# A change to a kernel

A Trainium2 kernel in raw Bass. Each change is traced through the code before it is run; then its result is given, and at the end why.

## The inputs

From the reference program:

~~~python
D_MODEL = 1024
BATCH = 1
SEQ = 256
DEPTH = 2
N_A_LAYERS = DEPTH // 2
N_B_LAYERS = DEPTH - N_A_LAYERS
HEAD_DIM = 64
RWKV_HEADS = D_MODEL // HEAD_DIM
DECAY_LORA = 64
AAA_LORA = 64
GATE_LORA = 160
ATTN_HEADS = D_MODEL // HEAD_DIM
KV_HEADS = 4
GROUP = ATTN_HEADS // KV_HEADS
WINDOW = 128
BLOCK = 128
D_FF = 2816
CONV_WIDTH = 3
RMS_EPS = 1e-6
GN_EPS = 64e-5
NEG_INF = -1e30
N_MIXERS = 2
CHUNK = 128
GMLP_WIDTH = 2 * D_MODEL
GMLP_GROUPS = 8
GMLP_GROUP_DIM = GMLP_WIDTH // GMLP_GROUPS
FOX_HEAD_DIM = 64
FOX_HEADS = D_MODEL // FOX_HEAD_DIM
FOX_WIDTH = FOX_HEADS * FOX_HEAD_DIM
Q_BLOCK = 128
D_FF_2 = 4 * D_MODEL
N_GMLP = (DEPTH + 1) // 2
N_FOX = DEPTH // 2
LN_EPS = 1e-5
_drawn_inputs = setup_inputs
def setup_inputs(seed=0):
    out = dict(first_inputs(seed))
    for name, value in second_inputs(seed + 1).items():
        if name != "x":
            out[name + "_2"] = value
    return out
def setup_inputs(seed=0):
    import zlib
    import numpy as np
    out = dict(_drawn_inputs(seed))
    spreads = {}
    factors = {'w_decay1': 8.0,
     'w_decay2': 8.0,
     'sinks': 5.565,
     'conv_b': 3.408,
     'gmlp_ln_g_2': 8.0,
     'gmlp_ln_b_2': 8.0,
     'fox_q_g_2': 30.947,
     'fox_k_g_2': 33.54,
     'mix_norm_g_2': 5.824,
     'mlp_norm_g_2': 3.805}
    for name, (base, spread) in spreads.items():
        noise = np.random.default_rng([zlib.crc32(name.encode()), seed]).standard_normal(out[name].shape)
        drawn = base * np.exp(spread * noise) if base else spread * noise
        out[name] = __import__('jax').numpy.asarray(drawn.astype(out[name].dtype))
    for name, factor in factors.items():
        out[name] = (out[name] * factor).astype(out[name].dtype)
    return out
~~~

## The kernel

This version passes the check below. Parts that the changes do not touch are left out, as marked.

~~~python
from contextlib import ExitStack
import concourse.bass as bass
from concourse import mybir
ACT = mybir.ActivationFunctionType
ALU = mybir.AluOpType
F32 = mybir.dt.float32
F32R = mybir.dt.float32r
AXX = mybir.AxisListType.X
P = 128
T = 256
NT = T // P
D = 1024
NF = D // P
H = 16
HD = 64
# ... lines 16 to 23 left out
V_NORM, V_MU, V_KVG, V_FQ, V_FK = 0, 64, 200, 208, 209
V_W0, V_A0, V_KK, V_KA, V_RK, V_MIX, V_MLP = 128, 136, 144, 152, 160, 168, 184
V_CW, V_CB, V_SPARE = 256, 520, 608
S_R, S_K, S_A, S_W, S_H, S_X, S_MA, S_MB = 0, 2048, 4096, 6144, 8192, 10248, 12296, 14344
# ... lines 28 to 30 left out
AT_S, AT_PT, AT_ST = 12288, 13440, 14208
# ... lines 32 to 35 left out
def weight_stream(A):
    slots, at = [], {}
    def u(w, c):
        return ("U", w, c)
# ... lines 40 to 42 left out
        at[name] = len(slots)
# ... lines 44 to 62 left out
        w, wd = A["w_up"][l], A["w_down"][l]
        phase(f"ffn{l}", skewed([[u(w, 256 * p), u(w, FF1 + 256 * p)] for p in range(NP1)],
                                [d(wd, 256 * p) for p in range(NP1)]))
    ffn(0)
    phase("kvd", [("DK", A["w_kv"], 512 * g) for g in range(2)])
    phase("q", [u(A["w_q"][0], 256 * q) for q in range(4)])
    phase("ao", [d(A["w_o_attn"][0], 256 * q) for q in range(4)])
    ffn(1)
    gin = A["gmlp_w_in_2"][0]
    phase("gv", [d(gin, 256 * q, 2048 + 1024 * h) for h in range(2) for q in range(4)])
    phase("gu", [u(gin, 256 * p) for p in range(NPG)])
    phase("gd", [d(A["gmlp_w_out_2"][0], 256 * p) for p in range(NPG)])
    def mlp(l):
        phase(f"mlp{l}", skewed([[u(A["mlp_w1_2"][l], 256 * p)] for p in range(NP2)],
                                [d(A["mlp_w2_2"][l], 256 * p) for p in range(NP2)]))
    mlp(0)
    fin = A["fox_w_in_2"][0]
    phase("fk", [d(fin, 256 * q, 1024) for q in range(4)])
    phase("fq", [d(fin, 256 * q) for q in range(4)])
    phase("fg", [d(fin, 256 * q, 3072) for q in range(4)])
    phase("fv", [d(fin, 256 * q, 2048) for q in range(4)])
    phase("fo", [d(A["fox_w_out_2"][0], 256 * q) for q in range(4)])
    mlp(1)
    return slots, at
def core_stages():
    def prepare(n):
        both = [0, 1]
        def st(name, gs=both):
            return [(name, n, g) for g in gs]
        return (st("sb") + st("ad") + st("sk", [0]) + st("a2") + st("sk", [1]) + st("tok") +
                [x for g in both for x in st("x1", [g]) + st("a4", [g])] +
                [x for g in both for x in st("x2", [g]) + st("a8", [g])] + st("rv") + st("yk") +
# ... lines 95 to 112 stand in the diff
    special = [n for n, s in enumerate(slots) if s[0] in ("L1A", "L1G", "L2", "G2")]
    def unit0(n):
        return 2 * (n - sum(s < n for s in special))
    unit_slot = [(n, j) for n in range(len(slots)) if n not in special for j in range(2)]
    stages = core_stages()
    stage_no = {s: k for k, s in enumerate(stages)}
    with ExitStack() as ctx:
        def sb(name, shape, dt=F32):
            return ctx.enter_context(nc.sbuf_tensor(name, shape, dt))
        def sem(name):
            return ctx.enter_context(nc.semaphore(name))
        x_sb = sb("x_sb", [P, NT, D])
        xs = sb("xs", [P, NT, D])
        raw = sb("raw", [P, RAW, 2048])
        uhi = sb("uhi", [P, RING, 1024], F32R)
        ulo = sb("ulo", [P, RING, 1024], F32R)
        xn_hi = sb("xn_hi", [P, NF, T], F32R)
        xn_lo = sb("xn_lo", [P, NF, T], F32R)
        xm_hi = sb("xm_hi", [P, NF, T], F32R)
        xm_lo = sb("xm_lo", [P, NF, T], F32R)
        sc_ = sb("scratch", [P, SCRATCH])
        gb = sb("gb", [P, 3, D])
        vec = sb("vec", [P, 640])
        ident = sb("ident", [P, P])
        ones = sb("ones", [P, P])
        bones = sb("bones", [P, P])
        causal = sb("causal", [P, P])
        tm = sb("tm", [P, 5, HD])
        stat = sb("stat", [P, 48])
        epsc = sb("epsc", [P, 4])
        lh = sb("lh", [P, T])
        tg = sb("tg", [P, 2, T])
        sm = sb("sm", [P, 128])
        ps = ctx.enter_context(nc.psum_tensor("ps", [P, 4096], F32))
        def S(off, n=2048):
            return sc_[:, off:off + n]
        def bank(b, n=512, off=0):
            return ps[:, 512 * b + off:512 * b + off + n]
        def acc(tok, half=None, base=0):
# ... lines 152 to 166 left out
        eS = sm[:, 80:104].rearrange("p (f c) -> p f c", c=3)
        omka = sm[:, 104:112]
        fqs = stat[:, 40:41]
        YG = S(S_R).rearrange("p (n c) -> p n c", c=D)
        S0 = S(S_W, 512).rearrange("p (f i) -> p f i", i=HD)
        def by_head(ap):
            return ap.rearrange("p (h i) -> p h i", i=HD)
        def by_pair(ap):
            return ap.rearrange("p (j u i) -> p j u i", u=2, i=HD)
        CORE_SLOT = {"Ad": 0, "A4": 0, "Xn": 0, "AdT": 1, "A4T": 1, "L": 1, "A2": 2, "A8": 2, "LT": 2,
                     "A2T": 3, "A8I": 3, "L2T": 3, "X": 4, "Z1": 4, "AoT": 5, "Z": 6}
        def core_buf(g, name):
            s = CORE_SLOT[name]
            return by_head(raw[:, (at["v"] + 2 * g + s // 4) % RAW, 512 * (s % 4):512 * (s % 4) + 512])
        def core_keys():
            return gb[:, 0:2, :].rearrange("p g (h k t) -> p g h k t", k=2, t=HD)
        def ra_view(u, jt, c):
            v = sc_[64 * u:64 * u + 64, 0:16384].rearrange("p (a b) -> p a b", b=8192)
            return v[:, :, T * jt + c.start:T * jt + c.stop]
        def core_kept(n, g, name):
            if n:
                v = f3(S(S_A if name == "ArbT" else S_K))[:, 4 * g:4 * g + 4, 0:P]
                return v.rearrange("p j (u t) -> p j u t", t=HD)
            r = S(S_W + 512 * (g + 1), 512) if name == "TT" else                 raw[:, (at["v"] + 2 * g + 1) % RAW, 1536:2048]
            return r.rearrange("p (j u t) -> p j u t", u=2, t=HD)
        def core_u(n):
            return S(S_X + 1024 * n, 1024)
        def core_tok(n, k):
            return S(S_X + 2048 + 2048 * n + 1024 * k, 1024)
        CORE_MM = {"ad": (("AdT", None),), "a2": (("AdT", "Ad"), ("Ad", "AdT")), "x1": (("A2", "X"),),
                   "a4": (("A2T", "A2"), ("A2", "A2T")), "x2": (("A4", "X"),), "a8": (("A4T", "A4"),),
                   "x3": (("A8", "X"),), "xn": (("X", "A8I"),), "l": (("Xn", "AoT"), ("AoT", "Xn")),
                   "l2": (("L", "LT"),), "z1": (("LT", "Z"),), "z2": (("L2T", "Z1"),)}
        CORE_NEED = {"ad": ["sb"], "a2": ["ad"], "x1": ["a2"], "a4": ["a2"], "x2": ["a4", "x1"], "a8": ["a4"],
                     "x3": ["a8", "x2"], "xn": ["x2"], "l": ["xn"], "l2": ["l"], "z1": ["l", "x3"],
                     "z2": ["l2", "z1"], "rv": ["sk"], "yk": ["sk"]}
        CORE_BANKS = {"sb": 2, "sk": 2, "a2": 2, "a4": 2, "l": 2, "tok": 2, "rs": 2, "y": 0, "ys": 0, "yk": 0}
# ... lines 204 to 209 stand in the diff
                turn += 1
                ring_total[b] += 1
                ring_bank[k].append(b)
                ring_use[k].append(ring_total[b])
        head_cols = xs[:, 0, 0:P].rearrange("p (f h) -> p f h", h=H)
        head_rows = xs[0:H, 1, :].rearrange("p (f c) -> p f c", c=P)
        def swa_kz(g, u):
            return S(W_KZ).rearrange("p (g u t) -> p g u t", u=2, t=T)[:, g, u, :]
        def fox_z(off):
            return S(off, 4096).rearrange("p (f u t) -> p f u t", u=2, t=T)
        def att_P(h):
            return S(AT_S + 384 * (h % 3), 384)
        def att_PT(h):
            return S(AT_PT + 384 * (h % 2), 384)
        def hid(buf, k):
            return buf[:, 2 * k:2 * k + 2, :]
        def ffn_buf(q):
            return 2 if q == NP1 - 1 else q % 2
        landed = [sem(f"landed{i}") for i in range(RAW)]
        hi_done = sem("hi_done")
        lo_done = sem("lo_done")
        unit_done = sem("unit_done")
        x_in = [sem(f"x_in{n}") for n in range(NT)]
        gains_in = sem("gains_in")
        consts_in = sem("consts_in")
        gb_in = [sem(f"gb_in{i}") for i in range(3)]
        built = sem("built")
        heads_built = sem("heads_built")
        pool_step = sem("pool_step")
        vec_ps = sem("vec_ps")
        vec_done = sem("vec_done")
        x_ready = sem("x_ready")
# ... lines 242 to 275 left out
        core_ps = sem("core_ps")
        moved = [sem(f"moved{b}") for b in range(4)]
# ... lines 278 to 341 left out
        def kind(n):
            return "D" if slots[n][0] in ("D", "DK") else "U"
# ... lines 344 to 375 left out
        def mm(o, l, r, start, stop):
            return nc.tensor.matmul(o, l, r, start=start, stop=stop, skip_group_check=True)
        def u_unit(pe, m, o, mhi, mlo, i=None, first_split=None, split_done=xlo_done):
            u = 0 if i is None else 12 * i
            pe.wait_ge(lo_done, u + m + 1)
            for k in range(NF):
# ... lines 382 to 384 left out
                mm(o, wh, mhi[:, k, :], k == 0, False)
                mm(o, wh, mlo[:, k, :], False, False)
                last = mm(o, wl, mhi[:, k, :], False, k == NF - 1)
            return last.then_inc(unit_done, 1)
        def d_unit(pe, m, lhi, llo, first, final, i=None, base=0):
# ... lines 390 to 392 left out
            for tok in range(NT):
                t = slice(P * tok, P * tok + P)
                for half in range(2):
                    c = slice(512 * half, 512 * half + 512)
                    mm(acc(tok, half, base), lhi[:, t], wh[:, c], first, False)
                    mm(acc(tok, half, base), lhi[:, t], wl[:, c], False, False)
                for half in range(2):
                    c = slice(512 * half, 512 * half + 512)
                    last = mm(acc(tok, half, base), llo[:, t], wh[:, c], False, final)
            return last.then_inc(unit_done, 1)
        def d_last_pair(pe, m, lhi, llo, base=0):
            for tok in range(NT):
                t = slice(P * tok, P * tok + P)
                for j in range(2):
# ... lines 407 to 409 left out
                    for half in range(2):
                        c = slice(512 * half, 512 * half + 512)
                        mm(acc(tok, half, base), lhi[:, j, t], wh[:, c], False, False)
                        mm(acc(tok, half, base), lhi[:, j, t], wl[:, c], False, False)
                    for half in range(2):
                        c = slice(512 * half, 512 * half + 512)
                        last = mm(acc(tok, half, base), llo[:, j, t], wh[:, c], False, j == 1)
# ... lines 417 to 432 left out
        def _(sp):
            for n in range(NT):
                sp.dma_start(x_sb[:, n, :], A["x"][0][P * n:P * n + P, :]).then_inc(x_in[n], 16)
            def load(n, i=None):
                s = slots[n]
                if n >= RAW:
# ... lines 439 to 443 left out
                    if at["v"] <= o < at["v"] + 4:
                        sp.wait_ge(core_ps, len(stages))
# ... lines 446 to 450 left out
                if s[0] == "U":
# ... lines 452 to 502 left out
        def _(pool):
            steps = [0]
            def step(ins):
                steps[0] += 1
                ins.then_inc(pool_step, 1)
                pool.wait_ge(pool_step, steps[0])
# ... lines 509 to 554 left out
            for h in range(2):
                r = slice(64 * h, 64 * h + 64)
# ... lines 557 to 564 left out
            def row(dst, src, s):
                n = src.shape[-1]
                pool.dma_start(dst, src.to_broadcast([P, n])).then_inc(s, 16)
            g = A["norm_g"]
            pool.wait_ge(core_ps, stage_no[("yk", 1, 1)] + 1)
# ... lines 570 to 585 left out
            pool.dma_start(S(AT_SINK, H), A["sinks"][0:1, :].to_broadcast([P, H])).then_inc(aux_in, 16)
# ... lines 587 to 590 left out
            pool.dma_start(S(G_BS, 1024), A["gmlp_b_s_2"].rearrange("a g t -> a (g t)").to_broadcast([P, 1024]))\
                .then_inc(aux_in, 16)
            pool.dma_start(S(G_LG, 2048), A["gmlp_ln_g_2"][0:1, :].to_broadcast([P, 2048])).then_inc(aux_in, 16)
            pool.dma_start(S(G_LB, 2048), A["gmlp_ln_b_2"][0:1, :].to_broadcast([P, 2048])).then_inc(aux_in, 16)
# ... lines 595 to 622 left out
        def _(pe):
# ... lines 624 to 657 left out
            def head_sums(sq, b):
                for f in range(NF):
                    last = mm(bank(b, T)[0:H, :], head_cols[:, f, :], sq[:, f, :], f == 0, f == NF - 1)
                last.then_inc(fsum_ps, 1)
            def spread(row, b0, done):
                for b in range(4):
                    for t in range(2):
                        last = mm(bank(b0 + b, T, T * t), head_rows[:, 2 * b + t, :], row, True, True)
# ... lines 666 to 674 left out
            for j in range(2):
                for k in range(NF):
                    pe.wait_ge(lmix_done, NF * j + k + 1)
                    last = mm(bank(j, T)[64 * j:64 * j + 64, :], l1a[:, 128 * k + 64 * j:128 * k + 64 * j + 64],
# ... lines 679 to 685 left out
            for j in range(2):
                pe.wait_ge(lora_done, j + 1)
                for q in range(4):
                    pe.wait_ge(proj_done, 4 + 4 * j + q - 3)
                    for t in range(2):
                        f = 2 * q + t
                        hj = slice(64 * j, 64 * j + 64)
                        last = mm(bank(4 + q, T, T * t), l2[hj, P * f:P * f + P], lh[hj, :], True, True)
# ... lines 694 to 697 left out
            for c0, c1 in ((0, 128), (128, 160)):
                for k in range(NF):
                    last = mm(bank(2 + c0 // 128, T)[0:c1 - c0, :], l1g[:, 160 * k + c0:160 * k + c1],
# ... lines 701 to 707 left out
            def before_v(k):
# ... lines 709 to 711 left out
                if k == 3:
                    pe.wait_ge(krecip_done, 1)
                    spread(k_norm, 4, core_ps)
            d_gemm(pe, "v", xn_hi, xn_lo, before=before_v)
            pe.wait_ge(rk_done, 1)
            pe.wait_ge(moved[0], 1)
            rk = f3(S(S_W))
            for tok in range(NT):
                for f in range(NF):
                    last = mm(bank(4, 2, 16 * tok + 2 * f), rk[:, f, P * tok:P * tok + P], rks[:, f, :], True, True)
            last.then_inc(core_ps, 1)
            pe.wait_ge(ops_done, 1)
            pe.wait_ge(v_done, 2)
            def wait_moved(stage):
                k = stage_no[stage]
                for b, use in zip(ring_bank[k], ring_use[k]):
                    pe.wait_ge(moved[b], use)
            rt, kt_, bt, at_ = (f3(S(q)) for q in (S_R, S_K, S_A, S_H))
            a8_stages = [st for st in stages if st[0] == "a8"]
            def core(name, i, g):
                k = stage_no[(name, i, g)]
                for b, use in zip(ring_bank[k], ring_use[k]):
                    if use > 1:
                        pe.wait_ge(moved[b], use - 1)
                o = [bank(4 + b) for b in ring_bank[k]]
                halves = [slice(0, 64), slice(64, 128)]
                if name in CORE_NEED:
                    for r in CORE_NEED[name]:
                        wait_moved((r, i, g))
                if name in ("sb", "sk"):
                    for j in range(4):
                        jt = 4 * g + j
                        for h in range(2):
                            for u in range(2):
                                hh, c = (h + u) % 2, slice(128 * i + 64 * ((h + u) % 2), 128 * i + 64 * ((h + u) % 2) + 64)
                                last = mm(o[u][halves[hh], 128 * j:128 * j + 128],
                                          (bt if name == "sb" else kt_)[halves[u], jt, c], ra_view(u, jt, c), True, True)
                elif name in CORE_MM:
                    if name == "xn":
                        pe.wait_ge(a8i_done, a8_stages.index(("a8", i, g)) + 1)
                    for e in range(8):
                        for n, (l, r) in enumerate(CORE_MM[name]):
                            for hh in halves:
                                rhs = ident[hh, hh] if r is None else core_buf(g, r)[hh, e, :]
                                last = mm(o[n][hh, HD * e:HD * e + HD], core_buf(g, l)[hh, e, :], rhs, True, True)
                elif name in ("rv", "yk"):
                    for e in range(8):
                        head = 8 * g + e
                        for hh in halves:
                            oo = o[0][hh, HD * e:HD * e + HD] if name == "rv" else                                 bank(2 * i + e % 2)[hh, HD * (head // 2):HD * (head // 2) + HD]
                            last = mm(oo, core_keys()[hh, g, e, int(name == "rv"), :],
                                      xs[hh, i, HD * head:HD * head + HD], name == "rv" or head < 2,
                                      name == "rv")
                elif name == "tok":
                    for q in range(2):
                        for j in range(4):
                            last = nc.tensor.transpose(o[q][:, P * j:P * j + P],
                                                       (bt, kt_)[g][:, 4 * q + j, P * i:P * i + P], ident[:, :])
# ... lines 770 to 800 stand in the diff
                                V, U = xs[hh, n, hc], core_u(n)[hh, hc]
                                if name == "y":
                                    oo = bank(2 * n + u)[hh, HD * j:HD * j + HD]
# ... lines 804 to 811 stand in the diff
            pe.wait_ge(landed[special[3] % RAW], landed_at(special[3]))
            for b in range(4):
                pe.wait_ge(moved[b], ring_total[b])
            g2 = raw[:, special[3] % RAW, :]
            for tok in range(NT):
                for half in range(2):
                    o = bank(4 + 2 * tok + half)
                    mm(o, tg0[:, P * tok:P * tok + P], g2[:, 512 * half:512 * half + 512], True, False)
                    last = mm(o, tg1[0:32, P * tok:P * tok + P], g2[0:32, 1024 + 512 * half:1536 + 512 * half],
                              False, True)
                last.then_inc(gate_ps, 1)
            pe.wait_ge(y_done, 2)
            transposes(1, YG)
            def before_o(k):
                pe.wait_ge(xlo_done, 8 if k == NF - 2 else k + 1)
            d_gemm(pe, "o", xn_hi, xn_lo, base=4, by_token=True, before=before_o)
            def conv_ffn(l, split):
                m0, HP0 = unit0(at[f"ffn{l}"]), l * NP1
                def up(p, i=None):
                    k = 0 if i is None else 2 * i
                    m = m0 if p == 0 else m0 + 4 + 6 * (p - 1) if p < NP1 - 1 else m0 + 6 * NP1 - 10
                    for part in range(2):
                        if p >= 2:
                            pe.wait_ge(tap_done, 2 * k + 2 * (HP0 + p) - 3 + part)
                        for j in range(2):
                            u_unit(pe, m + 2 * part + j, bank(4 + 2 * (p % 2) + part, T, T * j),
                                   xn_hi, xn_lo, i, split if p == 0 and part == 0 and j == 0 else None)
                def down(q, i=None):
                    pe.wait_ge(hlo_done, (0 if i is None else 2 * i) + HP0 + q + 1)
                    m = m0 + 8 + 6 * q if q < NP1 - 3 else m0 + 6 * (NP1 - 1) + 2 * (q - NP1 + 3)
                    b = ffn_buf(q)
                    if q == NP1 - 1:
                        d_last_pair(pe, m, hid(xm_hi, b), hid(xm_lo, b))
# ... lines 845 to 865 left out
            for e in range(4):
# ... lines 867 to 869 left out
                for j in range(2):
                    k = 2 * e + j
                    for tok in range(NT):
                        t, o = slice(P * tok, P * tok + P), bank(4 + tok)
                        mm(o, xm_hi[:, k, t], wh[:, j, :], k == 0, False)
                        mm(o, xm_hi[:, k, t], wl[:, j, :], False, False)
                        last = mm(o, xm_lo[:, k, t], wh[:, j, :], False, k == NF - 1)
# ... lines 877 to 888 left out
            def attention(a, name, q, k, v):
# ... lines 890 to 899 left out
                for h in range(H + 3):
                    if h < H:
# ... lines 902 to 905 left out
                        mm(o[:, 0:128], qh[:, 0:128], kh[:, 0:128], True, True)
                        mm(o[:, 128:384], qh[:, 128:256], kh, True, True).then_inc(att_ps, 1)
# ... lines 908 to 916 left out
                    if h >= 3:
# ... lines 918 to 920 left out
                        mm(bank(o, 64, oc), pt[:, 0:128], v(0, g), True, True)
                        mm(bank(o + 1, 64, oc), pt[:, 128:256], v(0, g), True, False)
                        mm(bank(o + 1, 64, oc), pt[:, 256:384], v(1, g), False, True).then_inc(att_o, 1)
# ... lines 924 to 963 left out
            def spatial(p):
# ... lines 965 to 969 left out
                for j in range(2):
                    for n in range(NT):
                        last = mm(o[:, T * j + P * n:T * j + P * n + P], vg[:, n, (2 * p + j) * P:(2 * p + j + 1) * P],
# ... lines 973 to 1030 left out
            def forget_logits():
# ... lines 1032 to 1035 left out
                for k in range(NF):
                    last = mm(o, wf[:, k, :], f3(S(F_V))[:, k, :], k == 0, k == NF - 1)
# ... lines 1038 to 1073 left out
        def _(act):
# ... lines 1075 to 1080 left out
            def step(ins):
                steps[0] += 1
                ins.then_inc(act_step, 1)
                act.wait_ge(act_step, steps[0])
            A_ = nc.scalar.activation
# ... lines 1086 to 1091 left out
            def rms(n, tok):
                A_(xs[:, tok, :], x_sb[:, tok, :], ACT.Square, accum_out=stat[:, tok:tok + 1]).then_inc(sq_done, 1)
                act.wait_ge(sq_done, NT * n + tok + 1)
                A_(stat[:, 2 + tok:3 + tok], stat[:, tok:tok + 1], ACT.Sqrt, bias=epsc[:, 0:1], scale=1.0 / D)\
                    .then_inc(rms_done, 1)
            def out_rms(k, tok, base):
                n = NT * (NT * k + tok)
                s0, s1, s2 = (stat[:, c + tok:c + tok + 1] for c in (8, 28, 30))
                A_(S(1024 * tok, 512), acc(tok, 0, base), ACT.Square, scale=D ** -0.5, accum_out=s0).then_inc(hsq_done, 1)
# ... lines 1101 to 1103 left out
                A_(S(1024 * tok + 512, 512), acc(tok, 1, base), ACT.Square, scale=D ** -0.5, accum_out=s2)\
# ... lines 1105 to 1122 left out
            def split_x(s, e, g, dst=xn_hi):
                for b in range(4):
# ... lines 1125 to 1127 left out
                    for f in range(2):
                        src = bank(b, T, T * f)
                        sc = 1.0 if g is None else col(g + 2 * b + f)
                        A_(dst[:, 2 * b + f, :], src, ACT.Copy, scale=sc).then_inc(xhi_done, 1)
            def proj(name, dst, pairs=4, scale=1.0, func=ACT.Copy, between=None, squares=None,
                     square_cols=None, after=None):
                m0 = unit0(at[name])
                for q in range(pairs):
# ... lines 1136 to 1138 left out
                    last = A_(dst[:, 2 * q:2 * q + 2, :], o, func, scale=scale)
                    if square_cols is not None:
                        for t in range(2):
                            last = A_(squares[:, 2 * q + t, :], o[:, t, :], ACT.Square,
                                      scale=col(square_cols + 2 * q + t))
# ... lines 1144 to 1161 left out
            for b in range(4):
                act.wait_ge(tr_done, b + 1)
                for f in range(2):
                    A_(hT[:, 2 * b + f, 1:T + 1], bank(b, T, T * f), ACT.Copy,
                       scale=col(V_NORM + 2 * b + f)).then_inc(hT_done, 1)
# ... lines 1167 to 1193 left out
            def decays():
                act.wait_ge(dd_done, 1)
                A_(S(S_X), S(S_MA), ACT.Exp, scale=-KAPPA)
                A_(eS, eS, ACT.Exp, scale=-KAPPA)
                act.wait_ge(dd_done, 2)
                A_(S(S_MB), S(S_MB), ACT.Exp, scale=-KAPPA)
            def decays_back():
                step(A_(S(S_MA), S(S_MA), ACT.Exp, scale=KAPPA))
                act.sem_inc(ee_done, 1)
            def key_scale():
                act.wait_ge(proj_done, 12)
                for f in range(NF):
                    last = A_(f3(S(S_W))[:, f, :], f3(S(S_A))[:, f, :], ACT.Identity, scale=col(V_KA + f),
# ... lines 1207 to 1216 left out
            act.wait_ge(core_ps, 5)
            A_(sm[:, 16:48], bank(4, 32), ACT.Copy).then_inc(moved[0], 1)
# ... lines 1219 to 1221 left out
            for k, (name, i, g) in enumerate(stages):
                if name not in (*core_act, "rv", "tok", "u"):
                    continue
                act.wait_ge(core_ps, k + 1)
                for q, b in enumerate(ring_bank[k]):
                    o = bank(4 + b)
                    if name in core_act:
                        ins = A_(core_buf(g, core_act[name][q]), by_head(o), ACT.Copy)
                    elif name == "rv":
                        ins = A_(core_u(i)[:, 512 * g:512 * g + 512], o, ACT.Copy)
                    elif name == "tok":
                        ins = A_(core_tok(i, g)[:, 512 * q:512 * q + 512], o, ACT.Copy)
                    else:
                        hh = slice(64 * (i % 2), 64 * (i % 2) + 64)
                        ins = A_(core_u(i // 2)[hh, 512 * g:512 * g + 512], o[hh, :], ACT.Copy)
                    ins.then_inc(moved[b], 1)
            for c in range(NT):
# ... lines 1239 to 1241 left out
                A_(stat[:, 32:48], stat[:, 16:32], ACT.Sqrt, bias=epsc[:, 1:2], scale=1.0 / HD)\
# ... lines 1243 to 1247 left out
            def conv_ffn(l):
                m0, HP0 = unit0(at[f"ffn{l}"]), l * NP1
                caf = [S(C_A, 512).rearrange("p (f t) -> p f t", t=T), S(C_B, 512).rearrange("p (f t) -> p f t", t=T)]
                def taps(q, i=None):
# ... lines 1252 to 1254 left out
                    for part in range(2):
                        for t in range(2):
                            k = part * 22 + 2 * q + t
                            w = vec[:, bass.ds(V_CW + (3 * l + 2) * 44 + k + c, 1)]
                            last = A_(caf[part][:, t, :], bank(4 + 2 * (q % 2) + part, T, T * t), ACT.Copy, scale=w)
# ... lines 1260 to 1302 left out
            for tok in range(NT):
                k_tok = bank(4 + tok, 256).rearrange("p (g c) -> p g c", c=HD)
                A_(kdup[:, tok, :, :, :], k_tok.unsqueeze(2).to_broadcast([P, 4, 2, HD]), ACT.Copy)\
# ... lines 1306 to 1314 left out
            proj("q", f3(S(W_Q)), scale=SCALE, between=swa_keys)
            warm(ACT.Exp)
            def attention(a, name, fox):
                N0, m0 = 16 * a, unit0(at[name])
                st = S(AT_ST, 160).rearrange("p (h k) -> p h k", k=10)
# ... lines 1320 to 1324 left out
                for h in range(H):
                    act.wait_ge(att_nm, N0 + h + 1)
                    pt = att_P(h)
                    if not fox:
                        A_(st[:, h, 8:10], st[:, h, 2:4], ACT.Exp, bias=S(AT_SINK, H)[:, h:h + 1])
                    A_(pt[:, 0:128], pt[:, 0:128], ACT.Exp, bias=st[:, h, 2:3], accum_out=st[:, h, 4:5])
                    A_(pt[:, 128:384], pt[:, 128:384], ACT.Exp, bias=st[:, h, 3:4],
                       accum_out=st[:, h, 5:6]).then_inc(att_exp, 1)
# ... lines 1333 to 1361 left out
            A_(stat[:, 24:26], stat[:, 22:24], ACT.Sqrt, bias=epsc[:, 2:3], scale=1.0 / 2048).then_inc(gstd_done, 1)
# ... lines 1363 to 1416 left out
            def head_rms(which):
                act.wait_ge(fss_done, 2 * which + 2)
                o = 64 * which
                A_(sm[:, o + 32:o + 64], sm[:, o:o + 32], ACT.Sqrt, bias=epsc[:, 0:1], scale=1.0 / HD)\
                    .then_inc(frms_done, 1)
            def head_half(which, b0, dst, g):
                for b in range(4):
                    act.wait_ge(ft_ps, 4 * which + b + 1)
                    A_(fox_z(dst)[0:64, 2 * b:2 * b + 2, 0, :], f3(bank(b0 + b))[0:64], ACT.Copy, scale=g[0:64, :])\
# ... lines 1426 to 1445 left out
            step(A_(t1, t1, ACT.Exp, scale=-1.0))
# ... lines 1447 to 1463 left out
        def _(dve):
# ... lines 1465 to 1470 left out
            def step(ins):
                steps[0] += 1
                ins.then_inc(dve_step, 1)
                dve.wait_ge(dve_step, steps[0])
                return ins
            TT, TS, STT = nc.vector.tensor_tensor, nc.vector.tensor_scalar, nc.vector.scalar_tensor_tensor
# ... lines 1477 to 1484 left out
            def norm(n, nxt_units=None):
                for tok in range(NT):
                    dve.wait_ge(rms_done, NT * n + tok + 1)
                    step(nc.vector.reciprocal(stat[:, 4 + tok:5 + tok], stat[:, 2 + tok:3 + tok]))
                    for c in ((slice(0, D),), (slice(0, D // 2), slice(D // 2, D)))[tok]:
# ... lines 1490 to 1501 left out
            def out_norm(n, nxt_units, k, row, loads, base=0):
                dve.wait_ge(gb_in[row], 16 * loads)
                for tok, (s, v) in enumerate(((tok_ps, n), (unit_done, nxt_units))):
# ... lines 1505 to 1510 left out
                    STT(x_sb[:, tok, :], xs[:, tok, :], stat[:, 12 + tok:13 + tok], x_sb[:, tok, :], ALU.mult, ALU.add)\
                        .then_inc((x_tok, x_ready)[tok], 1)
            def add_out(n, nxt_units, base=0):
                for tok, (s, v) in enumerate(((tok_ps, n), (unit_done, nxt_units))):
                    dve.wait_ge(s, v)
                    TT(x_sb[:, tok, :], x_sb[:, tok, :], acc(tok, base=base), ALU.add)\
# ... lines 1517 to 1528 left out
            def mix(k, dst, done=None):
                for f in range(NF):
                    last = STT(f3(S(dst))[:, f, :], f3(S(S_X))[:, f, :], col(V_MU + 8 * k + f), hT[:, f, 1:T + 1],
                               ALU.mult, ALU.add)
# ... lines 1533 to 1565 left out
            TS(omka, vec[:, V_KA:V_KA + 8], -1.0, 1.0, ALU.mult, ALU.add)
# ... lines 1567 to 1570 left out
            for k in range(4 * NF):
                last = nc.vector.tensor_tensor_scan(G4[:, k, :], ones[:, 0:HD], S(S_W)[:, HD * k:HD * k + HD], 0.0,
                                                    ALU.mult, ALU.add)
# ... lines 1574 to 1577 left out
            step(TT(eS, gend[:, :, 0:3], gmid[:, :, 0:3], ALU.subtract))
            TT(eS, eS, gmid[:, :, 1:4], ALU.add)
# ... lines 1580 to 1582 left out
            TT(S(S_MA).rearrange("p (k t) -> p k t", t=HD), G4,
               sm[:, 48:80].unsqueeze(2).to_broadcast([P, 4 * NF, HD]), ALU.subtract).then_inc(dd_done, 1)
# ... lines 1585 to 1606 left out
            dve.wait_ge(core_ps, 4)
            for q in range(4):
                kk = f3(S(S_H))[:, 2 * q:2 * q + 2, :]
                TT(kk, kk, f3(bank(4 + q)), ALU.mult).then_inc(moved[q], 1)
            for q in range(4):
                dve.wait_ge(moved[q], 1)
# ... lines 1613 to 1617 left out
            upto(26)
            dve.wait_ge(ops_done, 1)
            def heads8(mask):
                return tm[:, mask:mask + 1, :].to_broadcast([P, 4, HD])
            def half_heads(ap, u):
                return ap.rearrange("p (j u) t -> p j u t", u=2)[:, :, u, :]
            for k, (name, i, g) in enumerate(stages):
                if name not in ("sb", "sk", "x1", "x2", "a8", "x3", "z1", "z2", "rs", "st"):
                    continue
                if name != "a8":
                    dve.wait_ge(core_ps, k + 1)
                o = [bank(4 + b) for b in ring_bank[k]]
                if name == "a8":
                    dve.wait_ge(moved[ring_bank[k][0]], ring_use[k][0])
                    TT(core_buf(g, "A8I"), core_buf(g, "A8"), tm[:, 4:5, :].to_broadcast([P, 8, HD]), ALU.add)\
                        .then_inc(a8i_done, 1)
                    continue
                if name in ("sb", "sk"):
                    for u in range(2):
                        v = o[u].rearrange("p (j k t) -> p j k t", k=2, t=HD)
                        if name == "sk":
                            dst = core_keys()[:, g].rearrange("p (j u) k t -> p j u k t", u=2)[:, :, u]
                            ins = TT(dst, v, tm[:, 0:2, :].unsqueeze(1).to_broadcast([P, 4, 2, HD]), ALU.mult)
                        else:
                            last = TT(half_heads(core_buf(g, "AdT"), u), v[:, :, 1, :], heads8(2), ALU.mult)
                            if u == 1:
                                step(last)
                                TT(core_buf(g, "X"), core_buf(g, "AdT"), tm[:, 4:5, :].to_broadcast([P, 8, HD]), ALU.add)
                            TT(half_heads(core_buf(g, "AoT"), u), v[:, :, 1, :], heads8(3), ALU.mult)
                            ins = TT(core_kept(i, g, "ArbT")[:, :, u, :], v[:, :, 0, :], heads8(0),
                                     ALU.mult)
                        ins.then_inc(moved[ring_bank[k][u]], 1)
# ... lines 1650 to 1667 stand in the diff
                    if dst is None:
                        ins = TT(core_kept(i, g, "TT"), core_buf(g, a).rearrange("p (j u) t -> p j u t", u=2),
                                 o[0].rearrange("p (j u t) -> p j u t", u=2, t=HD), ALU.add)
                    else:
                        ins = TT(core_buf(g, dst), core_buf(g, a), o8, ALU.add)
                ins.then_inc(moved[ring_bank[k][0]], 1)
            def h16(ap):
                return ap.rearrange("p (h i) -> p h i", i=HD)
            def b16(ap):
                return ap.unsqueeze(2).to_broadcast([P, H, HD])
            dve.wait_ge(core_ps, len(stages))
            dve.wait_ge(gb_in[1], 16)
            dve.wait_ge(gb_in[2], 16)
            for c in range(NT):
                yk, t_, yg = S(S_K, 1024), S(S_A, 1024), YG[:, c, :]
                y_ps = acc(c).rearrange("p (u j i) -> p j u i", u=2, i=HD)
                pairs = stat[:, 16:32].rearrange("p (j u) -> p j u", u=2)
                step(nc.vector.tensor_reduce(pairs, y_ps, AXX, ALU.add))
                step(TS(stat[:, 16:32], stat[:, 16:32], 1.0 / HD, None, ALU.mult))
                TT(by_pair(yk), y_ps, pairs.unsqueeze(3).to_broadcast([P, 8, 2, HD]), ALU.subtract).then_inc(yc_done, 1)
                dve.wait_ge(ysq_done, c + 1)
                nc.vector.tensor_reduce(stat[:, 16:32], h16(t_), AXX, ALU.add).then_inc(yvar_done, 1)
                dve.wait_ge(ystd_done, c + 1)
                step(nc.vector.reciprocal(stat[:, 16:32], stat[:, 32:48]))
                step(TT(h16(yk), h16(yk), b16(stat[:, 16:32]), ALU.mult))
                step(TT(yk, yk, gb[:, 1, :], ALU.mult))
                TT(yk, yk, gb[:, 2, :], ALU.add)
                step(TT(h16(t_), h16(xs[:, c, :]), b16(bon[:, c, :]), ALU.mult))
                step(TT(yk, yk, t_, ALU.add))
                dve.wait_ge(gate_ps, c + 1)
                step(TT(yg, yk, ps[:, 2048 + 1024 * c:3072 + 1024 * c], ALU.mult))
                dve.sem_inc(y_done, 1)
# ... lines 1700 to 1704 left out
            def conv_ffn(l):
                m0, HP0 = unit0(at[f"ffn{l}"]), l * NP1
                c_ = [S(C_A, 512).rearrange("p (f t) -> p f t", t=T), S(C_B, 512).rearrange("p (f t) -> p f t", t=T)]
                def taps(q, i=None):
                    k, c = (0, 0) if i is None else (2 * i, 4 * i)
                    for back in (1, 2):
                        for part in range(2):
                            dve.wait_ge(tap_mid if back == 1 else tap_one,
                                        2 * k + 2 * (HP0 + q) + 1 + part)
                            for t in range(2):
                                n = part * 22 + 2 * q + t
                                w = vec[:, bass.ds(V_CW + (3 * l + 2 - back) * 44 + n + c, 1)]
                                o = c_[part][:, t, back:T]
                                last = STT(o, bank(4 + 2 * (q % 2) + part, T, T * t)[:, 0:T - back], w, o,
                                           ALU.mult, ALU.add)
                            last.then_inc(tap_one if back == 1 else tap_done, 1)
                def prod(q, i=None):
# ... lines 1722 to 1724 left out
                    for t in range(2):
                        last = STT(S(C_H + T * t, T), c_[1][:, t, :],
                                   vec[:, bass.ds(V_CB + 44 * l + 22 + 2 * q + t + c, 1)], S(C_G + T * t, T),
                                   ALU.add, ALU.mult)
# ... lines 1729 to 1764 left out
            def attention(a, name, fox):
                N0, m0 = 16 * a, unit0(at[name])
                st = S(AT_ST, 160).rearrange("p (h k) -> p h k", k=10)
                mask = S(AT_MASK, 384)
                def normalise(s):
                    dve.wait_ge(att_exp, N0 + 8 * s + 8)
                    dve.wait_ge(att_o, N0 + 8 * s + 8)
                    hs, cs = st[:, 8 * s:8 * s + 8, :], slice(512 * s, 512 * s + 512)
                    if not fox:
                        step(TT(hs[:, :, 4:6], hs[:, :, 4:6], hs[:, :, 8:10], ALU.add))
                    step(nc.vector.reciprocal(hs[:, :, 6:8], hs[:, :, 4:6]))
                    for n in range(NT):
                        last = TT(xs[:, n, cs].rearrange("p (h i) -> p h i", i=HD),
                                  bank(2 * s + n).rearrange("p (h i) -> p h i", i=HD),
                                  hs[:, :, 6 + n:7 + n].to_broadcast([P, 8, HD]), ALU.mult)
# ... lines 1780 to 1790 left out
                for h in range(H + 2):
                    if h < H:
# ... lines 1793 to 1797 left out
                        for b, (c0, c1) in enumerate(((0, 128), (128, 384))):
                            last = nc.vector.tensor_tensor_reduce(pt[:, c0:c1], o[:, c0:c1], mask[:, c0:c1], 1.0, -3e38,
                                                                  ALU.add, ALU.max, st[:, h, b:b + 1])
                        step(last)
                        if fox:
                            TS(st[:, h, 2:4], st[:, h, 0:2], -1.0, None, ALU.mult).then_inc(att_nm, 1)
                        else:
                            TS(st[:, h, 2:4], st[:, h, 0:2], S(AT_SINK, H)[:, h:h + 1], -1.0, ALU.max, ALU.mult)\
# ... lines 1806 to 1835 left out
            for b in range(2):
                last = TT(S(G_W + 512 * b, 512).rearrange("p (g t) -> p g t", t=P),
                          bank(6 + b).rearrange("p (g t) -> p g t", t=P),
                          causal[:, :].unsqueeze(1).to_broadcast([P, 4, P]), ALU.mult)
# ... lines 1840 to 1842 left out
            step(TT(stat[:, 20:22], sums[:, :, 0], sums[:, :, 1], ALU.add))
# ... lines 1844 to 1847 left out
            for tok in range(NT):
                upto(mu_ + 4 + tok)
                dve.wait_ge(gsq_done, tok + 1)
                STT(vg[:, tok, :], vg[:, tok, :], stat[:, 20 + tok:21 + tok], S(G_LG, 2048), ALU.add, ALU.mult)\
# ... lines 1852 to 1854 left out
            for tok in range(NT):
                upto(mu_ + 6 + tok)
                dve.wait_ge(gc_done, tok + 1)
                STT(vg[:, tok, :], vg[:, tok, :], stat[:, 26 + tok:27 + tok], S(G_LB, 2048), ALU.mult, ALU.add)\
                    .then_inc(vln_done, 1)
            upto(md + 1)
            def gate(q):
# ... lines 1862 to 1865 left out
                step(TT(S(C_A, 512).rearrange("p (k t) -> p k t", t=P), bank(q % 4).rearrange("p (k t) -> p k t", t=P),
                        S(G_BS + P * q, P).unsqueeze(1).to_broadcast([P, 4, P]), ALU.add))
# ... lines 1868 to 1906 left out
            TT(S(F_V), xn_hi[:, :, :].bitcast(F32).rearrange("p f t -> p (f t)"),
               xn_lo[:, :, :].bitcast(F32).rearrange("p f t -> p (f t)"), ALU.add).then_inc(xsum_done, 1)
            step(TS(fqs, vec[:, V_FQ:V_FQ + 1], SCALE, None, ALU.mult))
            mk, mq, mg, mv, mo = (unit0(at[n]) for n in ("fk", "fq", "fg", "fv", "fo"))
            def head_norms(which):
                for tok in range(NT):
                    dve.wait_ge(fsq_done, 2 * which + tok + 1)
                    o = 64 * which + 16 * tok
                    nc.vector.tensor_reduce(sm[:, o:o + 16], h16(S(F_V + D * tok, D)), AXX, ALU.add)\
# ... lines 1916 to 1944 left out
            step(TT(z, z, t1, ALU.add))
            nc.vector.tensor_tensor_scan(S(F_CUM, T)[0:H, :], ones[0:H, 0:1].to_broadcast([H, T]), z, 0.0,
                                         ALU.mult, ALU.add).then_inc(cum_done, 1)
# ... lines 1948 to 1979 left out
~~~

## The check

Each version is built for the chip and then run in the instruction-level simulator with its race detector on. The run must end, and the outputs must be finite and agree with the reference within bounds. A version can fail by a data race, a semaphore race, a deadlock, NaN or inf, wrong values, a read of memory that it has not written, or a refusal by the build. The simulator fills memory that was never written with NaN and refuses most reads of bytes that still belong to an earlier tile.

## Change 1, to the kernel above

~~~diff
--- before.py
+++ after.py
@@ -95,18 +95,27 @@
                 [x for g in both for x in st("x3", [g]) + st("xn", [g])] + st("l") +
                 [x for g in both for x in st("l2", [g]) + st("z1", [g])] + st("z2"))
     def advance(c):
-        first = [("rs", c, 0), ("ys", c, 0)] if c else []
-        return [first, [("u", c, 0), ("u", c, 1)], [("y", c, 0)] + ([("st", c, 0)] if c < 3 else [])]
-    stages = [("kn", q, 0) for q in range(4)] + [("bonus", 0, 0)] + prepare(0)
+        def both(name):
+            return [(name, c, 0), (name, c, 1)]
+        state = [st for g in (0, 1) for st in (("sv", c, g), ("st", c, g))]
+        return [both("rs") + both("ys") if c else [], both("u"), state + both("y")]
+    first = prepare(0)
+    stages = [("kn", q, 0) for q in range(4)] + [("bonus", 0, 0)] + first
     ahead = [part for c in (0, 1) for part in advance(c) if part]
     rest = prepare(1)
+    take = 2
     while rest:
-        stages += rest[:5]
-        rest = rest[5:]
+        stages += rest[:take]
+        rest = rest[take:]
+        take = 5
         if ahead:
             stages += ahead.pop(0)
-    for part in ahead + advance(2) + advance(3):
+    for part in ahead:
         stages += part
+    def eight(name, c):
+        return [(name, c, 0), (name, c, 1)]
+    stages += eight("rs", 2) + eight("sv", 2) + eight("u", 2) + eight("ys", 2) + eight("st", 2) + [("y", 2, 0)]
+    stages += eight("rs", 3) + eight("ys", 3) + eight("u", 3) + [("y", 2, 1)] + eight("y", 3)
     return stages
 def build(nc, A, out):
     slots, at = weight_stream(A)
@@ -204,6 +213,10 @@
         ring_bank, ring_use, ring_total = {}, {}, [0] * 4
         turn = 0
         for k, st in enumerate(stages):
+            if st[0] == "st":
+                n = stage_no[("sv", st[1], st[2])]
+                ring_bank[k], ring_use[k] = ring_bank[n], ring_use[n]
+                continue
             ring_bank[k], ring_use[k] = [], []
             for _ in range(CORE_BANKS.get(st[0], 1)):
                 b = turn % 4
@@ -770,31 +783,33 @@
                 else:
                     n, hh, c = i // 2, halves[i % 2], slice(64 * i, 64 * i + 64)
                     if name in ("rs", "ys"):
-                        wait_moved(("st", i - 1, 0))
+                        wait_moved(("st", i - 1, g))
                         if name == "rs":
-                            for q in range(2):
-                                wait_moved(("rv", n, q))
+                            wait_moved(("rv", n, g))
                         else:
                             pe.wait_ge(core_ps, stage_no[("yk", n, 1)] + 1)
-                        for j in range(8):
+                        for j in range(4 * g, 4 * g + 4):
                             for u in range(2):
                                 oo = o[u] if name == "rs" else bank(2 * n + u)
                                 last = mm(oo[hh, HD * j:HD * j + HD], (at_ if name == "rs" else rt)[halves[u], j, c],
                                           S0[halves[u], j, :], name == "rs", name == "rs")
                     elif name == "u":
                         wait_moved(("z2", n, g))
-                        wait_moved(("rs", i, 0) if i else ("rv", n, g))
+                        wait_moved(("rs", i, g) if i else ("rv", n, g))
                         for e in range(8):
                             head = 8 * g + e
                             last = mm(o[0][hh, HD * e:HD * e + HD], core_kept(n, g, "TT")[hh, e // 2, e % 2, :],
                                       by_head(core_u(n))[hh, head, :], True, True)
                     else:
-                        for q in range(2):
-                            wait_moved(("u", i, q))
-                            wait_moved(("tok" if name == "st" else "sb", n, q))
+                        if name != "sv":
+                            wait_moved(("u", i, g))
+                        else:
+                            for q in range(2):
+                                wait_moved(("tok", n, q))
                         if name == "y":
-                            pe.wait_ge(core_ps, stage_no[("ys", i, 0) if i else ("yk", n, 1)] + 1)
-                        for j in range(8):
+                            wait_moved(("sb", n, g))
+                            pe.wait_ge(core_ps, stage_no[("ys", i, g) if i else ("yk", n, 1)] + 1)
+                        for j in range(4 * g, 4 * g + 4):
                             for u in range(2):
                                 head = 2 * j + u
                                 hc = slice(HD * head, HD * head + HD)
@@ -804,8 +819,10 @@
                                     last = mm(oo, core_kept(n, j // 4, "ArbT")[hh, j % 4, u, :], U, False, True)
                                 else:
                                     oo = o[0][halves[u], HD * j:HD * j + HD]
-                                    mm(oo, core_tok(n, 1)[hh, hc], V, True, False)
-                                    last = mm(oo, core_tok(n, 0)[hh, hc], U, False, True)
+                                    if name == "sv":
+                                        last = mm(oo, core_tok(n, 1)[hh, hc], V, j == 4 * g, False)
+                                    else:
+                                        last = mm(oo, core_tok(n, 0)[hh, hc], U, False, True)
                 last.then_inc(core_ps, 1)
             for st in stages[5:]:
                 core(*st)
@@ -1650,18 +1667,20 @@
                     continue
                 if name == "rs":
                     hh = slice(64 * (i % 2), 64 * (i % 2) + 64)
+                    js = slice(4 * g, 4 * g + 4)
                     for u in range(2):
-                        r = by_pair(core_u(i // 2))[hh, :, u, :]
-                        TT(r, r, by_head(o[u])[hh], ALU.add).then_inc(moved[ring_bank[k][u]], 1)
+                        r = by_pair(core_u(i // 2))[hh, js, u, :]
+                        TT(r, r, by_head(o[u])[hh, js], ALU.add).then_inc(moved[ring_bank[k][u]], 1)
                     continue
                 o8 = by_head(o[0])
                 if name == "st":
-                    scale = eS[:, :, i:i + 1].to_broadcast([P, 8, HD])
+                    js = slice(4 * g, 4 * g + 4)
+                    scale = eS[:, js, i:i + 1].to_broadcast([P, 4, HD])
                     if i == 0:
-                        ins = TT(S0, o8, scale, ALU.mult)
+                        ins = TT(S0[:, js], o8[:, js], scale, ALU.mult)
                     else:
-                        step(TT(S0, o8, S0, ALU.add))
-                        ins = TT(S0, S0, scale, ALU.mult)
+                        step(TT(S0[:, js], o8[:, js], S0[:, js], ALU.add))
+                        ins = TT(S0[:, js], S0[:, js], scale, ALU.mult)
                 else:
                     dst, a = {"x1": ("X", "X"), "x2": ("X", "X"), "x3": ("Z", "X"), "z1": ("Z1", "Z"),
                               "z2": (None, "Z1")}[name]
~~~

### Trace

1. Hunks in order.
- `advance` and `stages`: "rs", "ys", "st" and "y" split by g; new "sv"; first take of 2; chunks 2 and 3 laid out by hand.
- Ring: "st" inherits `ring_bank`/`ring_use` of its "sv" and adds nothing to `ring_total`.
- PE: rs/ys/st/y run `j in range(4*g, 4*g+4)`; waits go per group; "sv" does the V product and "st" the U product.
- DVE: rs touches `core_u[hh, js]`; st touches `S0[:, js]`, reading `o8[:, js]`.

2. Stage order. `ahead` has five parts: u(0); sv,st,sv,st,y,y(0); rs,ys(1); u(1); state and y(1). The first follows sb(1,0), sb(1,1), after all of `prepare(0)`. Does PE ever wait for a later stage? u(0,g) waits z2(0,g) and rv(0,g), both in prepare(0). rs(1,g) waits st(0,g), one part earlier. Chunk 2 begins after the remaining `ahead` and after prepare(1): rs(2,g) waits st(1,g) and rv(1,g). Chunk 3 waits st(2,g), issued before it. Every wait points backwards. No sv or st exists for chunk 3, and nothing looks one up.

3. Ring counts. "sv" takes one bank by default. In chunk 2, let the turn start at t: rs(2,0) takes t,t+1; rs(2,1) t+2,t+3; sv(2,0) t; sv(2,1) t+1; u(2,0) t+2; u(2,1) t+3; ys none; st(2,g) reuses t and t+1. Then rs(3,0) takes t,t+1, and its `moved[b] >= use - 1` is met by the two st moves. Does sv go unmoved? DVE's name list lacks "sv", and st does `ins.then_inc(moved[ring_bank[k][0]], 1)`, once per use. Thus the final `pe.wait_ge(moved[b], ring_total[b])` is reached exactly. In state parts sv,st are adjacent, so no other user enters the bank.

4. Can two engines increment `moved[b]` out of order? Each PE use waits for use-1 before writing, and each mover waits for `core_ps` of that stage (k+1 of st, not sv). The increments are chained.

5. Written bits. sv for g=1: j=4,u=0 starts on partitions 0-63, clearing the bank's bits in quadrants 0 and 1; j=4,u=1 clears quadrants 2 and 3. j=5..7 have start False on clear bits and overwrite. The Trainium skill's PSUM page gives this rule: the clear covers the bank times the quadrants written. st then finds bits set in columns 64j..64j+63 and adds. Does a start fall in that bank between sv and st? In chunk 2 only u (other ring banks) and ys (banks 2,3, start False) intervene. The old flags started every (j,u); the sum is the same. The unwritten half of the bank is never read, since DVE takes `o8[:, js]`.

6. DVE slices. `by_pair(core_u)[hh, js, u, :]` is heads 2j+u, j in 4g..4g+3: heads 8g..8g+7, columns 512g..512g+511, precisely what rv(n,g) wrote. The PSUM side `by_head(o[u])[hh, js]` has shape [64,4,64], matching. `eS[:, js, i:i+1]` is [P,4,1], broadcast to [P,4,HD]. Each TT has at most one PSUM input. i=0 writes S0 halves before rs/ys(1,g), which wait st(0,g). Within st the add is stepped before the scale.

7. S0 overwritten while read? rs(i,g) and ys(i,g) precede st(i,g) on PE, and DVE waits `core_ps` of st(i,g); matmuls complete in program order. In chunk 2, ys(2,1) precedes st(2,0). S0 read by st(i,g) on DVE was written by st(i-1,g); PE's rs(i,g) waited for its move, which orders it.

8. Operands of sv, st, y. sv reads `core_tok(n, 1)` and V; it waits tok(n,0) and tok(n,1), which also covers st's `core_tok(n, 0)`. V was covered by `v_done`. st waits u(i,g), and heads 8g..8g+7 of U are those. y reads `core_kept(n, j // 4, "ArbT")` with j//4 = g, and waits sb(n,g) and u(i,g).

9. y(2,1) runs after u(3,*). ACT's u(3) move writes `core_u(1)[64:128]`; y(2,1) reads `core_u(1)[0:64]`. These are disjoint. rs(3) also touches only partitions 64-127.

10. Earlier reuse by chunk 1 preparation. sb(1,g) writes ArbT into S_A columns 0:P of each f, last read by tok(0,0) and sb(0); both precede it on PE. n=0's ArbT is at columns 1536:2048, slot 7 of `core_buf`, not named in CORE_SLOT. y(0) may therefore lag. n=0's TT is in S_W + 512(g+1), clear of S0.

11. Row tiles in one bank. ys(i) uses row tile `halves[u]`, bank 2n+u, output hh; y uses row tile hh. So ys u=1 (rows 64-127, bank 3, partitions 0-63) and y(2,*) u=1 (rows 0-63, same bank and quadrants) differ in row tile. The former y waited for the whole ys. Now y(2,0) waits only ys(2,0), while ys(2,1) was issued after u(2,*), so the u moves prove nothing. The PSUM page calls simultaneous writes from different row tiles a collision. Between them stand st(2,0) and st(2,1), 16 matmuls on row tile 0. Matmuls start and complete in program order, per the TensorE page, so ys(2,1) finishes before the last st does, and y(2,0) starts behind that row tile's stream. The bytes differ too: columns 256-511 against 0-255. Matching columns are guarded by `stage_no[("ys", i, g)] + 1`. Overlap is implausible, though no semaphore separates that pair.

12. The same pair elsewhere: y(1,0) waits u(1,0), issued after ys(1,1), so it is ordered. y(3,0) waits u(3,0), issued after ys(3,1): ordered. y(2,1) waits ys(2,1) directly.

13. End of the core. DVE and the loader wait `len(stages)`; PE increments `core_ps` once per stage, sv included. Pool uses `stage_no[("yk", 1, 1)]`, computed from the new list. `core_act` is defined in left-out lines; it needs no sv entry.

14. Weighing. Ring accounting, accumulation bits and group slices all close. The riskiest access is y(2,0) behind ys(2,1) in bank 3: byte-disjoint, 16 in-order matmuls apart, with the shared columns closed by the per-group `core_ps` wait. Should anything fail, a bank conflict there is the candidate. The forecast is a pass.

Verdict before the run: it passes the check (chance of passing: 79 in 100).

### Result

The version failed with a data race.

~~~text
PsumBankConflict: PSUM bank conflict (core 0): PE WRITE(ps) and the earlier PE WRITE(ps) both use PSUM bank 3, partitions 0-31, and nothing orders them: the earlier instruction is PE instruction #2053 and engine PE is only synchronized with PE instructions through #2045. PSUM collision: two Tensor Engine matmuls from different row tiles (stationary operands at SBUF partitions 64 and 0, tiling mode 64x64) write the same PSUM bank quadrant (partitions 0-63 and 0-63) without ordering. The PE array runs different row tiles of one tiling mode concurrently; on trn2 this is NRT error 1004 (PSUM_COLLISION) at 4 or more fp32 columns per matmul and silently wrong sums at 1-2 columns.
Prior Instruction I-3100 :  PE Matmult out=[dt.float32@ps_set+1984:[[4096, 64], [1, 64]]] in=[dt.float32@scratch_set+1055680:[[16392, 64], [1, 64]], dt.float32@scratch_set+1051008:[[16392, 64], [1, 64]]] start_tensor_calc=False stop_tensor_calc=False tile_size=(64, 64) tile_position=(64, 0)  update:S[core_ps]++1
Current Instruction I-3126 :  PE Matmult out=[dt.float32@ps_set+1536:[[4096, 64], [1, 64]]] in=[dt.float32@scratch_set+11336:[[16392, 64], [1, 64]], dt.float32@scratch_set+4160:[[16392, 64], [1, 64]]] start_tensor_calc=False stop_tensor_calc=True tile_size=(64, 64) tile_position=(0, 0) 
~~~

## Trying a fix

Step 11 named this pair: prior #2053 at `ps_set+1984` is `ys(2,1)`'s j=7, u=1 in bank 3; current, at 1536, is `y(2,0)`'s j=0. The wait reaches only #2045, eight matmuls earlier. `y` must await the last `ys` of its chunk.

~~~diff
--- before.py
+++ after.py
@@ -809,5 +809,5 @@
                         if name == "y":
                             wait_moved(("sb", n, g))
-                            pe.wait_ge(core_ps, stage_no[("ys", i, g) if i else ("yk", n, 1)] + 1)
+                            pe.wait_ge(core_ps, stage_no[("ys", i, 1) if i else ("yk", n, 1)] + 1)
                         for j in range(4 * g, 4 * g + 4):
                             for u in range(2):
~~~

With the wait at `ys(i,1)`, every row-tile-64 write into bank 3 completes before `y(2,0)` starts. Both `ys` stages of a chunk precede its `y` stages, so no wait points forward, and no count changes. In chunks 1 and 3 the `u` moves already implied this order. Ring banks are reused only after their moves, and `y(2,1)` shares no quadrants with `ys(3)`. A fault hidden behind this one is the main risk left. Chance of passing: 90 in 100.

The patched version passed the check.

The pass bears out the missing wait; the patched version was not run on a chip. It cures the fault and gives up only `y(2,0)` starting before `ys(2,1)` ends. The forecast's "every row-tile-64 write into bank 3 completes before `y(2,0)` starts" is false: `ys(3,*)` and `y(3,*)` write that bank from row tile 64 later, on partitions 64-127, so without conflict.

## Why change 1 failed

The Trainium skill's PSUM page decides: different row tiles of one tiling mode may not write one bank × quadrant unsynchronised, even in disjoint columns. Before the change a chunk had one `ys` stage, so the wait for `("ys", i, 0)` covered all of it. Chip harm is unclear: the skill's TensorE page has matmuls start and complete in program order, and 16 st matmuls lie between; the PSUM page still demands synchronisation.

The trace in hindsight. Step 11 found the exact pair, then dismissed it: "Overlap is implausible, though no semaphore separates that pair." It let program order and 16 intervening matmuls stand in for a wait, although the check runs a race detector and the PSUM page puts synchronisation of row tiles on software. It also counted columns 256-511 against 0-255 in the pair's favour; that page says a different address in the same bank × quadrant still collides. Step 14 repeated "byte-disjoint, 16 in-order matmuls apart", and its "shared columns closed" by the per-group wait was beside the point.

The printed code was enough: ys has its stationary at `halves[u]`, y at `hh`, both with output `bank(2 * n + u)[hh, ...]`, and the y wait names only its own g.

Step 5 is wrong that in chunk 2 "only u (other ring banks) and ys" come between sv and st: `sv(2,1)` also runs between `sv(2,0)` and `st(2,0)`, and `st(2,0)` between `sv(2,1)` and `st(2,1)`. Each uses the other group's ring bank, so the step's conclusion stands.

Step 12 holds: `y(1,0)` and `y(3,0)` wait for u moves issued after their ys stages. The matmul count of 16 and the ring counts also stand, and the patched version leaves both as they were.

To carry over. Program order and intervening matmuls do not count as that wait.
